# A change to a kernel

A Trainium2 kernel in raw Bass. Each change is traced through the code before it is run; then its result is given, and at the end why.

## The inputs

From the reference program:

~~~python
D_MODEL = 1024
BATCH = 1
SEQ = 256
DEPTH = 2
HEAD_DIM = 64
N_HEADS_A = D_MODEL // (2 * HEAD_DIM)
N_HEADS_B = D_MODEL // (2 * HEAD_DIM)
N_HEADS_C = D_MODEL // (2 * HEAD_DIM)
A_WIDTH = N_HEADS_A * HEAD_DIM
B_WIDTH = N_HEADS_B * HEAD_DIM
HYB_IN = 3 * A_WIDTH + 3 * B_WIDTH + N_HEADS_B
DIFF_QK = 2 * N_HEADS_C * HEAD_DIM
DIFF_V = N_HEADS_C * 2 * HEAD_DIM
D_FF = 2816
CONV_WIDTH = 3
ROPE_THETA = 10000.0
DILATED_PATTERNS = ((128, 1), (512, 4), (2048, 16))
BLOCK_Q = 128
NORM_EPS = 1e-6
SUBLN_EPS = 1e-5
N_EVEN = (DEPTH + 1) // 2
N_ODD = DEPTH // 2
CHUNK = 64
Q_BLOCK = 128
EPS = 1e-6
A_HEADS = 8
A_NOPE = 64
A_ROPE = 32
A_VDIM = 64
A_QLORA = 256
A_KVLORA = 128
B_HEADS = 4
B_DIM = 64
POOL_WINDOWS = (2, 4, 8, 16)
POOL_CH = 64
A_WIDTH_2 = A_HEADS * A_VDIM
B_WIDTH_2 = B_HEADS * B_DIM
C_WIDTH = len(POOL_WINDOWS) * POOL_CH
D_MIX = A_WIDTH_2 + B_WIDTH_2 + C_WIDTH
A_IN = A_QLORA + A_KVLORA + A_ROPE
B_IN = 3 * B_WIDTH_2
D_IN = A_IN + B_IN + C_WIDTH
def setup_inputs(seed=0):
    out = dict(first_inputs(seed))
    for name, value in second_inputs(seed + 1).items():
        if name != "x":
            out[name + "_2"] = value
    return out
def setup_inputs(seed=0):
    import zlib
    import numpy as np
    out = dict(_drawn_inputs(seed))
    spreads = {}
    factors = {'q_norm_g_2': 5.3,
     'kv_norm_g_2': 3.049,
     'final_g_2': 21.821,
     'pool_scale_2': 2.824,
     'b_group_2': 15.222}
    for name, (base, spread) in spreads.items():
        noise = np.random.default_rng([zlib.crc32(name.encode()), seed]).standard_normal(out[name].shape)
        drawn = base * np.exp(spread * noise) if base else spread * noise
        out[name] = __import__('jax').numpy.asarray(drawn.astype(out[name].dtype))
    for name, factor in factors.items():
        out[name] = (out[name] * factor).astype(out[name].dtype)
    return out
~~~

## The kernel

This version passes the check below. Parts that the changes do not touch are left out, as marked.

~~~python
import math
import numpy as np
import concourse.bass as bass
from concourse import mybir
from contextlib import ExitStack
F32 = mybir.dt.float32
F32R = mybir.dt.float32r
ALU = mybir.AluOpType
ACT = mybir.ActivationFunctionType
AX = mybir.AxisListType
P = 128
S = 256
NT = S // P
D = 1024
KT = D // P
HD = 64
DFF = 2816
FT = DFF // P
NFB = FT // 2
# ... lines 20 to 26 left out
AHEAD = 2
# ... lines 28 to 31 left out
MLA_QK = 96
MLA_SCALE = float(MLA_QK) ** -0.5
G0W, G1W, G2W = 416, 512, 512
C_FB = 0
C_HYB = 1
C_HYB_OUT = C_HYB + 12
C_FFN = [C_HYB_OUT + 4, 0]
C_DIFF = C_FFN[0] + 3 * NFB
# ... lines 40 to 55 left out
SMALL, SMALL_N = _columns([
# ... lines 57 to 59 left out
CONST, CONST_N = _columns([
# ... lines 61 to 65 left out
MLA_BANKS = (2, 0)
# ... lines 67 to 69 left out
T_L0, T_L0O, T_F0, T_L1, T_L1O, T_F1 = range(6)
def t_layer(l, j):
    return 6 + 4 * l + j
def build(nc, x, stream, small, const, fgain, out):
    es = ExitStack()
    with es:
# ... lines 76 to 88 left out
        qT = sb("qT", [P, 8, S])
        kT = sb("kT", [P, 8, S])
# ... lines 91 to 97 left out
        sm = sb("scores_masked", [P, 2, 384])
        probs = sb("probs", [P, 4, 384])
        pr, prT = probs[:, 0:2, :], probs[:, 2:4, :]
# ... lines 101 to 103 left out
        zm, sw = sb("stick_z", [P, 4, 384]), probs
        mla_tok = (qk_tok[:, :, 0:384], c_tok)
# ... lines 106 to 141 left out
        B = [es.enter_context(nc.psum_tensor(f"bank{i}", [P, 512], F32)) for i in range(8)]
# ... lines 143 to 152 left out
        qk_tok_ready, qk_tr, qkT_ready, v_ready = map(sem, ("qk_tok_ready", "qk_transposed", "qkT_ready", "v_ready"))
        rope_ready = sem("rope_ready")
        f_z, f_neg, f_ln, negc_ready = map(sem, ("forget_z_ready", "forget_neg_ready", "forget_ln_ready", "neg_c_ready"))
        s_done, nm_ready, p_ready, p_tr, pT_ready, pv_done, o_done = map(sem, (
# ... lines 157 to 173 left out
        z_done, na_ready, nexp_ready, ln_ready, sp_ready, cum_done, d_ready, a_ready, spv_done = map(sem, (
# ... lines 175 to 180 left out
        def cs(name, a=0, b=None):
            lo, hi = CONST[name]
            return con[:, lo + a:hi if b is None else lo + b]
        def ps(name, a=0, b=None):
            lo, hi = SMALL[name]
            return sml[:, lo + a:hi if b is None else lo + b]
        ident = cs("ident")
# ... lines 188 to 209 left out
        def _(pool):
# ... lines 211 to 228 left out
            for j in range(8):
# ... lines 230 to 232 left out
                nc.gpsimd.tensor_tensor(hrs[:, cols], msq[:, cols], cs("minus_half", 0, 2), ALU.pow).then_inc(hrs_ready, 1)
            rms()
            rms()
            for l in range(LAYERS):
# ... lines 237 to 240 left out
                nc.gpsimd.tensor_tensor(crs[:, :], msq[:, 4:8], cs("minus_half", 0, 4), ALU.pow).then_inc(c_rstd_ready, 1)
# ... lines 242 to 251 left out
        def _(act):
# ... lines 253 to 258 left out
            def split(c, off=0):
                if isinstance(off, int) and c + RING * off >= NCHUNK:
                    return
                u = c % RING
                act.wait_ge(chunk_in[u], (off + c // RING) * 16 + 16)
                if c >= RING or not isinstance(off, int):
                    act.wait_ge(chunk_used, off * RING + (c - RING + 1))
                n = WIDTH.get(c, CH) // 2
                for half in range(2):
                    cols = slice(half * n, half * n + n)
                    nc.scalar.activation(wh[:, u, cols], raw[:, u, cols], ACT.Copy).then_inc(w_high, 1)
            def rms(additions, by_half=False):
                order = [(t, half) for half in range(2) for t in range(NT)] if by_half else \
                    [(t, half) for t in range(NT) for half in range(2)]
                for i, (t, half) in enumerate(order):
# ... lines 274 to 278 left out
                    ins = nc.scalar.activation(tok[:, t, cols], h[:, t, cols], ACT.Square, scale=float(D) ** -0.5,
# ... lines 280 to 282 left out
            def high(q, dst, gain, free):
                act.wait_ge(chunk_used, free) if free else None
                nk = dst.shape[1]
                for b in range(T_BANKS[q]):
                    act.wait_ge(t_done, T_BASE[q] + b + 1)
                    for k in range(2 * b, min(2 * b + 2, nk)):
                        ins = nc.scalar.activation(dst[:, k, :], B[4 + b][:, (k % 2) * S:(k % 2) * S + S], ACT.Copy,
                                                   scale=gain(k))
                    ins.then_inc(t_high, 1)
            def one(k):
                return cs("ones", 0, 1)
            def qkT_copy(n, dst, tile, rows=P):
                for t in range(NT):
                    act.wait_ge(qk_tr, 2 * n + t + 1)
                    nc.scalar.activation(dst[0:rows, tile:tile + 4, t * P:(t + 1) * P],
                                         B[6 + t][0:rows, :].rearrange("p (a s) -> p a s", a=4), ACT.Copy)\
                        .then_inc(qkT_ready, 1)
            def copy_v(c, banks, at, src=None):
# ... lines 301 to 308 stand in the diff
                    for t, lo, hi in ((0, 0, 128), (1, 128, 384)):
                        ins = nc.scalar.activation(pr[:, a % 2, lo:hi], sm[:, a % 2, lo:hi], ACT.Exp,
                                                   bias=nmax[:, a, t:t + 1], scale=-1.0,
                                                   accum_out=den[:, a, t:t + 1])
                    ins.then_inc(p_ready, 1)
                    if between is not None:
                        between(a)
            def head_squares(a):
                if a % 2 and a >= 3:
                    j = (a - 3) // 2
                    act.wait_ge(o_done, 16 + 2 * j + 2)
                    for t in range(NT):
                        ins = nc.scalar.activation((rope_a, rope_b)[j // 4][:, t, (j % 4) * P:(j % 4 + 1) * P],
# ... lines 322 to 334 stand in the diff
            def plain(c0, n):
                for c in range(c0, c0 + n):
                    split(c + AHEAD)
            def glu(l):
                c0 = C_FFN[l]
                nc_b, nc_w = SMALL["conv_b"][0] + l * FT, SMALL["conv_w"][0] + l * 3 * FT
                def tile(f, fi, u, c, off, lookahead):
# ... lines 342 to 346 left out
                    nc.scalar.activation(conv[:, u, :], B[4 + u][:, 0:S], ACT.Identity, bias=bcol,
                                         scale=wcol).then_inc(conv_init, 1)
                    if lookahead is not None:
# ... lines 350 to 352 left out
                def high_part(fi, u, buf, free):
                    act.wait_ge(hid_ready, fi + 1)
                    if free is not None:
# ... lines 356 to 358 left out
                plain(c0, 1)
                tile(0, f0, 0, c0, 0, c0 + 1 + AHEAD)
# ... lines 361 to 363 left out
                with act.Fori(0, (NFB - 1) // 2) as i:
                    for j in range(2):
                        c = c0 + 2 + 3 * j
                        for u in range(2):
                            fi = i * 4 + (f0 + 2 + 2 * j + u)
                            f = i * 4 + (2 + 2 * j + u)
                            if u == 0:
                                split(c + AHEAD, i * 2)
                            tile(f, fi, u, c + u, i * 2, c + 1 + AHEAD if u == 0 else None)
# ... lines 373 to 375 left out
            def moe(l):
                c0 = C_LAYER[l] + C_MOE
                e0, g0 = l * NE, l * NG
                def gathered(g):
                    for b in range(2):
                        act.wait_ge(gx_done, 2 * (g0 + g) + b + 1)
                        for k in range(4 * b, 4 * b + 4):
                            ins = nc.scalar.activation(xh[:, k, (g % 2) * P:(g % 2 + 1) * P],
                                                       B[2 + b][:, (k % 4) * P:(k % 4 + 1) * P], ACT.Copy,
                                                       scale=ps("norm2_g", l * KT + k, l * KT + k + 1))
# ... lines 386 to 395 left out
                def turn(i, c, off, end=False, extra=None):
                    split(c + AHEAD, off)
                    if extra is not None:
                        extra()
                    high_part(i + e0)
                    split(c + 1 + AHEAD, off)
                    silu(i + (e0 + 1), c + 1, off)
                    if not end:
                        split(c + 2 + AHEAD, off)
# ... lines 405 to 412 left out
                nc.scalar.activation(rw[:, 13, 0:2], rw[:, 12, 0:2], ACT.Exp).then_inc(r_exp2, 1)
# ... lines 414 to 424 left out
                for g in range(NG):
# ... lines 426 to 429 left out
                    turn(EG * g + 2, c + 6, 0, False, None if end else lambda: gathered(g + 1))
                    with act.Fori(3, EG - 1 - end) as i:
                        turn(i + EG * g, c, i)
                    turn(EG * (g + 1) - 1 - end, c + 3 * (EG - 1 - end), 0, end)
# ... lines 434 to 437 left out
                split(c0 + 3 * NE - 2 + AHEAD)
                split(c0 + 3 * NE - 1 + AHEAD)
                result(NG - 1, c0 + 3 * NE - 1)
                with act.If(overflow):
                    turn_is = over_turn[l]
                    act.wait_ge(turn_is, 2)
                    for k in range(KT):
                        nc.scalar.activation(x_over[:, k, :], B[2 + k // 4][:, (k % 4) * P:(k % 4 + 1) * P], ACT.Copy,
                                             scale=ps("norm2_g", l * KT + k, l * KT + k + 1))
# ... lines 447 to 462 left out
            split(AHEAD)
            act.wait_ge(chunk_used, C_FB + 1)
            nc.scalar.activation(f_w[0], B[2][0:8, 0:S], ACT.Identity,
                                 bias=sml[0:8, SMALL["b_f"][0]:SMALL["b_f"][1]]).then_inc(f_z, 1)
            act.wait_ge(f_neg, 1)
# ... lines 468 to 474 stand in the diff
            high(T_F0, xh, lambda k: ps("ffn_g", k, k + 1), C_FFN[0])
            split(C_FFN[0] - 1 + AHEAD)
            glu(0)
            rms(2)
# ... lines 479 to 486 stand in the diff
            rms(3, True)
            high(T_F1, xh, lambda k: ps("ffn_g", KT + k, KT + k + 1), C_FFN[1])
            split(C_FFN[1] - 1 + AHEAD)
            glu(1)
            rms(4)
            for l in range(LAYERS):
# ... lines 493 to 495 left out
                plain(c0, 2)
# ... lines 497 to 502 left out
                plain(c0 + 2, 2)
# ... lines 504 to 506 left out
                plain(c0 + 4, 2)
                copy_v(c0 + 5, 0, 512)
                def stick(function, first, n, ready, done, x, **kw):
                    for i in range(first, first + n):
                        act.wait_ge(ready, 4 * l + i + 1)
                        nc.scalar.activation(x[:, i, :], x[:, i, :], function, **kw).then_inc(done, 1)
                def mla_plain(i, at, with_v):
                    first = MLA_BANKS[i % 2]
                    act.wait_ge(*((mla_group, 2 * l + i // 2 + 1) if i % 2 == 0 else (chunk_used, c0 + C_UQ + i // 2 + 1)))
                    act.wait_ge(qk_tr, 2 * (n + at) + 2)
                    for t in range(NT):
                        src = B[first + t][:, 0:512 if with_v else 384].rearrange("p (a d) -> p a d", a=4)
                        if with_v:
                            nc.scalar.activation(v[:, t, 256 * (i % 2):256 * (i % 2) + 256].rearrange("p (a d) -> p a d", a=4),
                                                 src[:, :, HD:2 * HD], ACT.Copy).then_inc(v_ready, 1)
                        nc.scalar.activation(mla_tok[i % 2][:, t, :].rearrange("p (a d) -> p a d", a=4)[:, :, 0:HD],
                                             src[:, :, 0:HD], ACT.Copy).then_inc(mla_q_copied, 1)
                stick(ACT.Exp, 0, 2, na_ready, nexp_ready, sw)
                mla_plain(0, 0, False)
                mla_plain(1, 0, False)
                stick(ACT.Exp, 2, 2, na_ready, nexp_ready, sw)
                qkT_copy(n + 1, qT, 0, MLA_QK)
                stick(ACT.Ln, 0, 4, nexp_ready, ln_ready, sw, bias=1.0)
                mla_plain(2, 1, True)
# ... lines 531 to 549 stand in the diff
                plain(c0 + C_OUT2, 3)
                rms(6 + 2 * l, True)
                high(t_layer(l, 3), xh, lambda k: ps("norm2_g", l * KT + k, l * KT + k + 1), c0 + C_ROUTER)
                split(c0 + C_ROUTER - 1 + AHEAD)
                plain(c0 + C_ROUTER, 1)
                act.wait_ge(r_sub, l + 1)
                nc.scalar.activation(rw[:, 2, 0:8], rw[:, 1, 0:8], ACT.Exp).then_inc(r_exp, 1)
# ... lines 557 to 559 left out
        def _(dve):
# ... lines 561 to 566 left out
            def split(c, off=0):
                if isinstance(off, int) and c + RING * off >= NCHUNK:
                    return
                u = c % RING
                n = WIDTH.get(c, CH) // 2
                for half in range(2):
                    cols = slice(half * n, half * n + n)
                    dve.wait_ge(w_high, off * (2 * RING) + (2 * c + half + 1))
                    ins = tt(wl[:, u, cols], raw[:, u, cols], wh[:, u, cols].bitcast(F32), ALU.subtract)
                ins.then_inc(w_low, 1)
            def plain(c0, n):
                for c in range(c0, c0 + n):
                    split(c + AHEAD)
# ... lines 580 to 586 left out
            def low(q, dst, hi, gain):
                nk = dst.shape[1]
                for b in range(T_BANKS[q]):
                    dve.wait_ge(t_high, T_BASE[q] + b + 1)
                    for k in range(2 * b, min(2 * b + 2, nk)):
                        ins = stt(dst[:, k, :], B[4 + b][:, (k % 2) * S:(k % 2) * S + S], gain(k),
                                  hi[:, k, :].bitcast(F32), ALU.mult, ALU.subtract)
                    ins.then_inc(t_low, 1)
            def one(k):
                return cs("ones", 0, 1)
            def rope(n, c, banks, cos, sin):
                dve.wait_ge(chunk_used, c + 1)
                for t in range(NT):
                    src = B[banks + t][:, :].rearrange("p (a d) -> p a d", a=8)
                    co = cs(cos, t * HD, (t + 1) * HD).unsqueeze(1).broadcast_to([P, 8, HD])
                    si = cs(sin, t * HD, (t + 1) * HD).unsqueeze(1).broadcast_to([P, 8, HD])
# ... lines 603 to 610 left out
            def scaled(n, c, banks, parts):
                dve.wait_ge(chunk_used, c + 1)
                for t in range(NT):
                    dve.wait_ge(qk_tr, 2 * (n - 1) + t + 1)
# ... lines 615 to 635 stand in the diff
                        link(ts(rden[:, a, :], rden[:, a, :], lamb[:, 6:7], None, ALU.mult))
                    dve.wait_ge(pv_done, first + a + 1)
                    for t in range(NT):
                        z = B[4 + a % 2][:, t * dv:(t + 1) * dv]
                        col = (a // 2 if diff else a) * dv
                        o = tok[:, t, col:col + dv]
                        if diff and a % 2:
                            ins = stt(o, z, rden[:, a, t:t + 1], o, ALU.mult, ALU.add)
                        else:
# ... lines 645 to 661 stand in the diff
                    dve.wait_ge(hrs_ready, j + 1)
                    for t in range(NT):
                        o = tok[:, t, j * P:(j + 1) * P]
# ... lines 665 to 668 left out
            def add_bank(t, half, c):
                if c is None:
# ... lines 671 to 676 left out
            def out_projection(c0):
                split(c0 + AHEAD)
                split(c0 + 1 + AHEAD)
                for half in range(2):
                    add_bank(0, half, None)
                    add_bank(1, half, c0 + 2 * half + 1)
                    if half == 0:
                        split(c0 + 2 + AHEAD)
# ... lines 685 to 781 left out
            def moe(l):
# ... lines 783 to 800 left out
                def turn(e, c, off, weight, end=False, extra=None):
                    split(c + AHEAD, off)
                    if extra is not None:
                        extra()
                    low_part(e)
                    split(c + 1 + AHEAD, off)
                    hidden(e + 1, weight)
                    if not end:
                        split(c + 2 + AHEAD, off)
# ... lines 810 to 868 left out
            split(AHEAD)
            for j in range(2):
                lo = SMALL["lam"][0] + 2 * j * HD
                link(nc.vector.tensor_tensor_reduce(lamw[:, :], sml[:, lo:lo + HD], sml[:, lo + HD:lo + 2 * HD], 1.0, 0.0,
# ... lines 873 to 878 left out
            dve.wait_ge(f_ln, 1)
            dve.wait_ge(f_neg, 1)
            link(tt(f_w[5], f_w[4], f_w[3], ALU.add))
# ... lines 882 to 891 stand in the diff
                if g < 2:
                    rope(n, c, banks, *(("cos_q", "sin_q"), ("cos_k", "sin_k"))[g])
                else:
# ... lines 895 to 902 stand in the diff
            normed(1)
            low(T_F0, xl, xh, lambda k: ps("ffn_g", k, k + 1))
            split(C_FFN[0] - 1 + AHEAD)
            glu(0)
            normed(2)
            low(T_L1, xl, xh, lambda k: ps("attn_g", KT + k, KT + k + 1))
# ... lines 909 to 916 stand in the diff
            normed(3)
            low(T_F1, xl, xh, lambda k: ps("ffn_g", KT + k, KT + k + 1))
            split(C_FFN[1] - 1 + AHEAD)
            glu(1)
            gained(4, 1)
            for l in range(LAYERS):
# ... lines 923 to 926 left out
                plain(c0, 4)
                dve.wait_ge(c_rstd_ready, l + 1)
                for t in range(NT):
# ... lines 930 to 932 left out
                    tt(rope_a[:, t, 0:32], kr, cs("cos_m", 32 * t, 32 * t + 32), ALU.mult)
                    tt(rope_b[:, t, 0:16], kr[:, 16:32], cs("sin_m", 32 * t, 32 * t + 16), ALU.mult)
                    link(tt(rope_b[:, t, 16:32], kr[:, 0:16], cs("sin_m", 32 * t + 16, 32 * t + 32), ALU.mult))
                    tt(kr_tok[:, t, :], rope_a[:, t, 0:32], rope_b[:, t, 0:32], ALU.add).then_inc(c_tok_ready, 1)
                scaled(n, c0 + 3, 2, [(0, 256, HD ** -0.5), (256, 512, 1.0)])
                low(t_layer(l, 1), cl, ch, lambda k: ps("c_g", l * 3 + k, l * 3 + k + 1))
                def stick_masked(first):
                    for i in range(first, first + 2):
                        dve.wait_ge(z_done, 4 * l + i + 1)
                        link(tt(zm[:, i, :], B[4 + i % 2][:, 0:384], cs("strict"), ALU.add))
                        stt(sw[:, i, :], zm[:, i, :], -1.0, zm[:, i, :], ALU.mult, ALU.min).then_inc(na_ready, 1)
                def mla_rotated(i):
                    first = MLA_BANKS[i]
                    for t in range(NT):
                        dve.wait_ge(mla_q_copied, 8 * l + 2 * i + t + 1)
                        src = B[first + t][:, 0:384].rearrange("p (a d) -> p a d", a=4)
                        a = rope_a[:, t, 0:128].rearrange("p (a d) -> p a d", a=4)
                        b = rope_b[:, t, 0:128].rearrange("p (a d) -> p a d", a=4)
                        co = cs("cos_m", 32 * t, 32 * t + 32).unsqueeze(1).broadcast_to([P, 4, 32])
                        si = cs("sin_m", 32 * t, 32 * t + 32).unsqueeze(1).broadcast_to([P, 4, 32])
# ... lines 953 to 955 left out
                        tt(mla_tok[i][:, t, :].rearrange("p (a d) -> p a d", a=4)[:, :, 64:96], a, b, ALU.add)\
                            .then_inc(qk_tok_ready, 1)
                def mla_shared(i):
                    for t in range(NT):
                        dve.wait_ge(mla_q_copied, 8 * l + 4 + 2 * i + t + 1)
                        nc.vector.tensor_copy(mla_tok[i][:, t, :].rearrange("p (a d) -> p a d", a=4)[:, :, 64:96],
                                              kr_tok[:, t, :].unsqueeze(1).broadcast_to([P, 4, 32]))\
                            .then_inc(qk_tok_ready, 1)
                def stick_minus(first):
                    for i in range(first, first + 2):
                        dve.wait_ge(cum_done, 4 * l + i + 1)
                        tt(zm[:, i, :], zm[:, i, :], B[4 + i % 2][:, 0:384], ALU.subtract).then_inc(d_ready, 1)
                split(c0 + 4 + AHEAD)
                split(c0 + 5 + AHEAD)
# ... lines 970 to 973 left out
                for i in range(4):
                    dve.wait_ge(ln_ready, 4 * l + i + 1)
                    stt(sw[:, i, :], zm[:, i, :], 0.0, sw[:, i, :], ALU.max, ALU.add).then_inc(sp_ready, 1)
# ... lines 977 to 980 left out
                def other_outputs(a):
                    if a == 6:
                        dve.wait_ge(pool_y, l + 1)
                        scale = ps("pool_scale", l * 256, l * 256 + 256).unsqueeze(1).broadcast_to([P, NT, 256])
# ... lines 985 to 991 stand in the diff
                split(c0 + C_OUT2 + 1)
                out_projection(c0 + C_OUT2)
                normed(6 + 2 * l)
                low(t_layer(l, 3), xl, xh, lambda k: ps("norm2_g", l * KT + k, l * KT + k + 1))
                split(c0 + C_ROUTER - 1 + AHEAD)
                plain(c0 + C_ROUTER, 1)
# ... lines 998 to 1000 left out
        def _(pe):
# ... lines 1002 to 1006 left out
            def group(c0, n, banks, width, q=None, done=None):
                kt = KT // n
                for j in range(n):
                    u = (c0 + j) % RING
                    pe.wait_ge(w_low, c0 + j + 1)
                    for t in range(NT):
                        for kk in range(kt):
                            k = j * kt + kk
                            if q is not None and t == 0 and k % 2 == 0:
# ... lines 1016 to 1019 left out
                        if done is not None and j == n - 1 and t < NT - 1:
# ... lines 1021 to 1023 left out
            def narrow(c, width, o, q):
                u = c % RING
                pe.wait_ge(w_low, c + 1)
                for k in range(KT):
                    lo = k * width
                    if k % 2 == 0:
                        pe.wait_ge(t_low, T_BASE[q] + k // 2 + 1)
                    ins = product(o[0:width, 0:S], wh[:, u, lo:lo + width], wl[:, u, lo:lo + width], xh[:, k, :], xl[:, k, :],
# ... lines 1032 to 1036 left out
            def normed_transposes(q):
# ... lines 1038 to 1040 left out
                for t in range(NT):
                    for b in range(T_BANKS[q]):
                        if t and b % 2 == 0:
                            pe.wait_ge(tok_ready, n + 2 + b // 2)
                        for k in (2 * b, 2 * b + 1):
                            at = (k % 2) * S + t * P
                            ins = nc.tensor.transpose(B[4 + b][:, at:at + P], tok[:, t, k * P:(k + 1) * P], ident)
                        if t:
                            ins.then_inc(t_done, 1)
            def transposes(q, src, need, nk=KT, sem=None):
                pe.wait_ge(tok_ready if sem is None else sem, need)
                for b in range(T_BANKS[q]):
                    for k in range(2 * b, min(2 * b + 2, nk)):
                        for t in range(NT):
                            at = (k % 2) * S + t * P
                            ins = nc.tensor.transpose(B[4 + b][:, at:at + P], src[:, t, k * P:(k + 1) * P], ident)
# ... lines 1057 to 1059 left out
            def qk_transposes(n, width=P, src=qk_tok):
                for t in range(NT):
                    pe.wait_ge(qk_tok_ready, 2 * n + t + 1)
                    if n:
                        pe.wait_ge(qkT_ready, 2 * (n - 1) + t + 1)
                    for j in range(4):
# ... lines 1066 to 1072 stand in the diff
                    if g in (2, 3):
                        pe.wait_ge(qk_tok_ready, 2 * (n0 + g - 2) + 2)
                    if g in (4, 5):
                        pe.wait_ge(qk_tok_ready, 2 * (n0 + g - 2) + 2)
                    b = 2 * (g % 2)
# ... lines 1078 to 1088 stand in the diff
                        ins = mm(o[:, lo:hi], q[:, t * P:(t + 1) * P], k[:, 0:hi - lo], start=True, stop=f is None)
                        if f is not None:
                            ins = mm(o[:, lo:hi], f, f_w[4][:, 0:hi - lo], start=False, stop=True)
                    ins.then_inc(s_done, 1)
                def turn(a):
                    pe.wait_ge(p_ready, first + a + 1)
# ... lines 1095 to 1101 stand in the diff
                    if a >= 2:
                        pe.wait_ge(o_done, first + a - 1)
                    z = B[4 + a % 2]
                    pt = prT[:, a % 2, :]
# ... lines 1106 to 1124 stand in the diff
                              bank_done))
            def clear():
                for i in range(4):
                    mm(B[i][:, :], zero[:, 0:P], zero[:, :], start=True, stop=False, skip_group_check=True)
            def down(c, off, buf, last):
                u = c % RING
                pe.wait_ge(w_low, off * RING + (c + 1))
                for t in range(NT):
                    for half in range(2):
                        for k in range(2):
                            lo = k * D + half * 512
                            ins = product(B[2 * half + t][:, :], gh[:, buf, k, t * P:(t + 1) * P],
                                          gl[:, buf, k, t * P:(t + 1) * P], wh[:, u, lo:lo + 512], wl[:, u, lo:lo + 512],
# ... lines 1138 to 1141 left out
            def glu(l):
                c0 = C_FFN[l]
                f0 = l * FT
                def up(fi, u, c, off, q=None):
                    if u is not None and (not isinstance(off, int) or c >= c0 + 2):
# ... lines 1147 to 1149 left out
                    for g in range(2):
                        for k in range(KT):
                            lo = k * 2 * P + g * P
                            if q is not None and g == 0 and k % 2 == 0:
                                pe.wait_ge(t_low, T_BASE[q] + k // 2 + 1)
                            ins = product(B[4 + u][:, g * S:(g + 1) * S], wh[:, s, lo:lo + P], wl[:, s, lo:lo + P],
# ... lines 1156 to 1169 left out
            def moe(l):
# ... lines 1171 to 1217 left out
                def down_sums(e, c, off, last):
# ... lines 1219 to 1221 left out
                    for half in range(2):
                        for k in range(2):
                            lo = k * D + half * 512
# ... lines 1225 to 1229 left out
                def turn(e, c, off, g, last=False, first=None):
                    up(e + 1, c, off, g, lambda: turn_hid(e))
                    if first is not None:
                        if first:
                            pe.wait_ge(ys_ready, 2 * (g0 + first))
                        clear_sums()
                    down_sums(e, c + 2, off, last)
# ... lines 1237 to 1243 left out
                mm(o[:, 136:140], cs("ones"), hot[1], start=False, stop=True).then_inc(place_done, 1)
# ... lines 1245 to 1279 left out
                with pe.If(overflow):
# ... lines 1281 to 1287 left out
                    for t in range(NT):
                        nc.tensor.transpose(B[6][:, t * P:(t + 1) * P], pick[:, t, 0, :], ident)
# ... lines 1290 to 1293 left out
                    with pe.Fori(0, EG) as e:
# ... lines 1295 to 1302 left out
                        for k in range(2):
                            ins = nc.tensor.transpose(B[6][:, k * P:(k + 1) * P], hid[:, 0, k * P:(k + 1) * P], ident)
# ... lines 1305 to 1307 left out
                        for half in range(2):
                            for k in range(2):
                                lo = k * D + half * 512
                                ins = mm(B[half][:, :], hid_over[:, k * P:(k + 1) * P], chunk_over[:, lo:lo + 512],
# ... lines 1312 to 1321 left out
            toks = [0]
            def tokens_ready():
                toks[0] += 2
# ... lines 1325 to 1349 stand in the diff
            glu(1)
            for l in range(LAYERS):
                c0 = C_LAYER[l]
                n = 8 + 5 * l
                vr = 8 + 6 * l
# ... lines 1355 to 1358 left out
                for j in group(c0 + 4, 2, [B[0][:, :], B[1][:, :]], G2W):
                    if j == 0:
                        transposes(t_layer(l, 1), c_tok, 2 * l + 2, 3, c_tok_ready)
                        qk_transposes(n)
                ready(t_layer(l, 1))
                def stick_scores(first):
                    for i in range(first, first + 2):
# ... lines 1366 to 1368 left out
                        r = (i % 2) * HD
                        q, k = sT[r:r + HD, i // 2, :], sT[r:r + HD, 2 + i // 2, :]
                        mm(b[:, 0:S], k[:, 0:P], q, start=True, stop=True)
                        mm(b[:, S:384], k[:, P:S], q[:, P:S], start=True, stop=True).then_inc(z_done, 1)
                def stick_sums(first):
                    for i in range(first, first + 2):
                        pe.wait_ge(sp_ready, 4 * l + i + 1)
                        if i >= 2:
                            pe.wait_ge(d_ready, 4 * l + i - 1)
                        o = B[4 + i % 2]
                        mm(o[:, 0:S], cs("upper"), sw[:, i, 0:S], start=True, stop=False, skip_group_check=True)
                        mm(o[:, P:S], cs("ones"), sw[:, i, S:384], start=False, stop=True, skip_group_check=True)
                        mm(o[:, S:384], cs("upper"), sw[:, i, S:384], start=True, stop=True, skip_group_check=True)\
                            .then_inc(cum_done, 1)
                def latent_q(g):
                    u = (c0 + C_UQ) % RING
                    for t in range(NT):
                        for k in range(2):
                            lo = k * 768 + g * 384
                            ins = product(B[MLA_BANKS[g] + t][:, 0:384], ch[:, k, t * P:(t + 1) * P],
                                          cl[:, k, t * P:(t + 1) * P], wh[:, u, lo:lo + 384], wl[:, u, lo:lo + 384],
                                          k == 0, k == 1)
                    ins.then_inc(chunk_used if g else mla_group, 1)
                def latent_kv(g):
                    u = (c0 + C_UKV) % RING
                    pe.wait_ge(qk_tok_ready, 2 * (n + 1 + g) + 2)
                    for t in range(NT):
                        lo = g * 512
                        ins = product(B[MLA_BANKS[g] + t][:, :], ch[:, 2, t * P:(t + 1) * P], cl[:, 2, t * P:(t + 1) * P],
                                      wh[:, u, lo:lo + 512], wl[:, u, lo:lo + 512], True, True)
# ... lines 1399 to 1402 left out
                pe.wait_ge(qkT_ready, 2 * n + 2)
                stick_scores(0)
                pe.wait_ge(v_ready, vr + 2)
                latent_q(1)
                stick_scores(2)
                qk_transposes(n + 1, MLA_QK, mla_tok[0])
                pe.wait_ge(w_low, c0 + C_UKV + 1)
                latent_kv(0)
                qk_transposes(n + 2, MLA_QK, mla_tok[1])
                latent_kv(1)
# ... lines 1413 to 1421 stand in the diff
                            o = B[6 + g // 2][0:HD, (g % 2) * S:(g % 2 + 1) * S]
                            col = 768 + g * HD
                            mm(o, v[:, 0, col:col + HD], cs("pool", g * 384, g * 384 + S), start=True, stop=False,
                               skip_group_check=True)
                            ins = mm(o[:, P:S], v[:, 1, col:col + HD], cs("pool", g * 384 + S, (g + 1) * 384),
                                     start=False, stop=True, skip_group_check=True)
                        ins.then_inc(pool_d, 1)
                    if a == 3:
                        pe.wait_ge(pool_dT, l + 1)
                        for t in range(NT):
                            for g in range(4):
                                lo = SMALL["pool_w"][0] + (l * 4 + g) * HD
                                at = t * S + g * HD
                                ins = mm(B[6][:, at:at + HD], dT[:, g, t * P:(t + 1) * P], sml[0:HD, lo:lo + HD],
                                         start=True, stop=True)
                        ins.then_inc(pool_y, 1)
                        for i in range(4):
                            pe.wait_ge(a_ready, 4 * l + i + 1)
                            lo, col = i * HD, 512 + i * HD
                            z0, z1 = (B[7][:, t * S + lo:t * S + lo + HD] for t in range(NT))
                            mm(z0, zm[:, i, 0:P], v[:, 0, col:col + HD], start=True, stop=True)
# ... lines 1443 to 1450 stand in the diff
                n = NG + NE
                narrow(c0 + C_ROUTER, n, B[0], t_layer(l, 3))
                pe.wait_ge(r_biased, l + 1)
                for t in range(NT):
                    ins = nc.tensor.transpose(B[0][:, S + t * n:S + (t + 1) * n], rT[:, t * P:(t + 1) * P], ident[0:n, 0:n])
# ... lines 1456 to 1465 left out
def _constants():
    f = np.float32
    con = np.zeros((P, CONST_N), f)
    def put(name, a):
        lo, hi = CONST[name]
        con[0:a.shape[0], lo:hi] = a.reshape(a.shape[0], hi - lo)
    i = np.arange(P)
    put("ident", np.eye(P, dtype=f))
# ... lines 1474 to 1480 left out
    put("dilated", packed(np.where(count > 0, np.log(np.maximum(count, 1)), NEG).astype(f)))
    put("causal", packed(np.where(lag >= 0, 0.0, NEG).astype(f)))
    put("chunked", packed(np.where(s // 64 <= t // 64, 0.0, NEG).astype(f)))
# ... lines 1484 to 1523 left out
        for lo, hi in groups:
# ... lines 1525 to 1546 left out
        c0 = C_LAYER[l]
# ... lines 1548 to 1560 left out
def _small(a):
    small = np.zeros((P, SMALL_N), np.float32)
    def put(name, part):
        lo, hi = SMALL[name]
# ... lines 1565 to 1598 left out
~~~

## The check

Each version is built for the chip and then run in the instruction-level simulator with its race detector on. The run must end, and the outputs must be finite and agree with the reference within bounds. A version can fail by a data race, a semaphore race, a deadlock, NaN or inf, wrong values, a read of memory that it has not written, or a refusal by the build. The simulator fills memory that was never written with NaN and refuses most reads of bytes that still belong to an earlier tile.

## Change 1, to the kernel above

~~~diff
--- before.py
+++ after.py
@@ -301,8 +301,8 @@
                 act.wait_ge(chunk_used, c + 1)
                 for t in range(NT):
                     nc.scalar.activation(v[:, t, at:at + 512], B[banks + t][:, :], ACT.Copy).then_inc(v_ready, 1)
-            def softmaxes(first, n, between=None):
-                for a in range(n):
+            def softmaxes(first, heads, between=None):
+                for a in heads:
                     act.wait_ge(nm_ready, first + a + 1)
                     if a >= 2:
                         act.wait_ge(p_tr, first + a - 1)
@@ -322,13 +322,15 @@
                                                    tok[:, t, j * P:(j + 1) * P], ACT.Square,
                                                    accum_out=hss[:, 2 * j + t:2 * j + t + 1])
                     ins.then_inc(hss_ready, 1)
-            def projections(c0, qk_first, attention):
+            def projections(c0, qk_first, first):
                 for g in range(6):
                     c = c0 + 2 * g
                     split(c + AHEAD)
                     if 1 <= g <= 4:
                         n = qk_first + g - 1
                         qkT_copy(n, (qT, kT)[(g - 1) % 2], 4 * ((g - 1) // 2))
+                    if g == 5:
+                        softmaxes(first, (0, 1))
                     split(c + 1 + AHEAD)
                     if g >= 4:
                         copy_v(c + 1, 2 * (g % 2), 512 * (g - 4))
@@ -468,7 +470,7 @@
             link(nc.scalar.activation(f_w[2], f_w[1], ACT.Exp))
             nc.scalar.activation(f_w[3], f_w[2], ACT.Ln, bias=1.0).then_inc(f_ln, 1)
             projections(C_HYB, 0, 0)
-            softmaxes(0, 16)
+            softmaxes(0, range(2, 16))
             high(T_L0O, xh, one, C_HYB_OUT)
             plain(C_HYB_OUT, 3)
             rms(1, True)
@@ -479,8 +481,8 @@
             high(T_L1, xh, lambda k: ps("attn_g", KT + k, KT + k + 1), C_DIFF)
             act.wait_ge(lam_sum, 1)
             nc.scalar.activation(lamb[:, 2:4], lamb[:, 0:2], ACT.Exp).then_inc(lam_exp, 1)
-            projections(C_DIFF, 4, 0)
-            softmaxes(16, 16, head_squares)
+            projections(C_DIFF, 4, 16)
+            softmaxes(16, range(2, 16), head_squares)
             head_squares(17)
             high(T_L1O, xh, lambda k: gain_sub[:, 0:1], C_DIFF_OUT)
             plain(C_DIFF_OUT, 3)
@@ -531,19 +533,17 @@
                 qkT_copy(n + 2, qT, 4, MLA_QK)
                 mla_plain(3, 2, True)
                 qkT_copy(n + 3, kT, 0, MLA_QK)
+                softmaxes(32 + 8 * l, (0, 1))
                 qkT_copy(n + 4, kT, 4, MLA_QK)
+                stick(ACT.Exp, 0, 4, d_ready, a_ready, zm)
                 def other_mixers(a):
-                    if a == 0:
-                        stick(ACT.Exp, 0, 2, d_ready, a_ready, zm)
-                    if a == 1:
-                        stick(ACT.Exp, 2, 2, d_ready, a_ready, zm)
                     if a == 2:
                         act.wait_ge(pool_d, l + 1)
                         for j in range(2):
                             ins = nc.scalar.activation(dT[:, 2 * j:2 * j + 2, :],
                                                        B[6 + j][0:HD, :].rearrange("p (g s) -> p g s", g=2), ACT.Copy)
                         ins.then_inc(pool_dT, 1)
-                softmaxes(32 + 8 * l, 8, other_mixers)
+                softmaxes(32 + 8 * l, range(2, 8), other_mixers)
                 split(c0 + C_OUT2)
                 split(c0 + C_OUT2 + 1)
                 high(t_layer(l, 2), xh, one, c0 + C_OUT2)
@@ -615,21 +615,21 @@
                     for a, b, f in parts:
                         ins = ts(qk_tok[:, t, a:b], B[banks + t][:, a:b], f, None, ALU.mult)
                     ins.then_inc(qk_tok_ready, 1)
-            def attention(first, n, masks, scale, dv, diff, between=None):
+            def attention(first, n, masks, scale, dv, diff, between=None, score_bank=0, turned_bank=6):
                 def scores(a):
                     dve.wait_ge(s_done, first + a + 1)
                     if a >= 2:
                         dve.wait_ge(p_ready, first + a - 1)
                     for t, lo, hi in ((0, 0, 128), (1, 128, 384)):
                         ins = nc.vector.tensor_tensor_reduce(
-                            sm[:, a % 2, lo:hi], B[a % 2][:, lo:hi], cs(masks(a), lo, hi), -scale, 3e38,
+                            sm[:, a % 2, lo:hi], B[score_bank + a % 2][:, lo:hi], cs(masks(a), lo, hi), -scale, 3e38,
                             ALU.add, ALU.min, nmax[:, a, t:t + 1])
                     ins.then_inc(nm_ready, 1)
                 def probs(a):
                     dve.wait_ge(p_tr, first + a + 1)
                     if a >= 2:
                         dve.wait_ge(pv_done, first + a - 1)
-                    nc.vector.tensor_copy(prT[:, a % 2, :], B[2 + a % 2][:, 0:384]).then_inc(pT_ready, 1)
+                    nc.vector.tensor_copy(prT[:, a % 2, :], B[turned_bank + a % 2][:, 0:384]).then_inc(pT_ready, 1)
                 def outputs(a):
                     link(nc.vector.reciprocal(rden[:, a, :], den[:, a, :]))
                     if diff and a % 2:
@@ -645,17 +645,20 @@
                             ins = ts(o, z, rden[:, a, t:t + 1], None, ALU.mult)
                     ins.then_inc(o_done, 1)
                     dve.wait_ge(o_done, first + a + 1)
-                scores(0)
-                scores(1)
-                probs(0)
-                for a in range(n):
-                    if a + 2 < n:
-                        scores(a + 2)
-                    if a + 1 < n:
-                        probs(a + 1)
-                    outputs(a)
-                    if between is not None:
-                        between(a)
+                def start():
+                    scores(0)
+                    scores(1)
+                def rest():
+                    probs(0)
+                    for a in range(n):
+                        if a + 2 < n:
+                            scores(a + 2)
+                        if a + 1 < n:
+                            probs(a + 1)
+                        outputs(a)
+                        if between is not None:
+                            between(a)
+                return start, rest
             def head_norms(a):
                 if a % 2 and a >= 3:
                     j = (a - 3) // 2
@@ -882,10 +885,13 @@
             link(nc.vector.memset(f_w[2], 1.0))
             nc.vector.tensor_tensor_scan(f_w[4], f_w[2], f_w[5], 0.0, ALU.mult, ALU.add)\
                 .then_inc(negc_ready, 1)
-            def projections(c0, qk_first, kinds):
+            def projections(c0, qk_first, kinds, start):
                 for g in range(6):
                     c = c0 + 2 * g
-                    plain(c, 2)
+                    split(c + AHEAD)
+                    if g == 5:
+                        start()
+                    split(c + 1 + AHEAD)
                     if g < 4:
                         kinds(g, qk_first + g, c + 1, 2 * (g % 2))
             def kinds0(g, n, c, banks):
@@ -895,8 +901,9 @@
                     scaled(n, c, banks, [(0, 512, HD ** -0.5 if g == 2 else 1.0)])
             def kinds1(g, n, c, banks):
                 rope(n, c, banks, *(("cos_q", "sin_q"), ("cos_k", "sin_k"))[g % 2])
-            projections(C_HYB, 0, kinds0)
-            attention(0, 16, lambda a: "dilated" if a < 8 else "causal", 1.0, HD, False)
+            start, rest = attention(0, 16, lambda a: "dilated" if a < 8 else "causal", 1.0, HD, False)
+            projections(C_HYB, 0, kinds0, start)
+            rest()
             nc.vector.engine_nop().then_inc(tok_ready, 2)
             low(T_L0O, xl, xh, one)
             out_projection(C_HYB_OUT)
@@ -909,8 +916,9 @@
             dve.wait_ge(lam_exp, 1)
             link(tt(lamb[:, 5:6], lamb[:, 3:4], lamb[:, 2:3], ALU.subtract))
             link(ts(lamb[:, 6:7], lamb[:, 5:6], -LAM_INIT, None, ALU.add))
-            projections(C_DIFF, 4, kinds1)
-            attention(16, 16, lambda a: "causal", 1.0, P, True, head_norms)
+            start, rest = attention(16, 16, lambda a: "causal", 1.0, P, True, head_norms)
+            projections(C_DIFF, 4, kinds1, start)
+            rest()
             head_norms(17)
             low(T_L1O, xl, xh, lambda k: gain_sub[:, 0:1])
             out_projection(C_DIFF_OUT)
@@ -985,7 +993,9 @@
                         tt(tok[:, :, 768:1024], B[6][:, :].rearrange("p (t d) -> p t d", t=NT), scale, ALU.mult)
                         dve.wait_ge(spv_done, l + 1)
                         nc.vector.tensor_copy(tok[:, :, 512:768], B[7][:, :].rearrange("p (t d) -> p t d", t=NT))
-                attention(32 + 8 * l, 8, lambda a: "chunked", MLA_SCALE, HD, False, other_outputs)
+                start, rest = attention(32 + 8 * l, 8, lambda a: "chunked", MLA_SCALE, HD, False, other_outputs, 2, 0)
+                start()
+                rest()
                 nc.vector.engine_nop().then_inc(tok_ready, 2)
                 split(c0 + C_OUT2)
                 low(t_layer(l, 2), xl, xh, one)
@@ -1066,7 +1076,7 @@
                         ins = nc.tensor.transpose(B[6 + t][0:width, j * P:(j + 1) * P],
                                                   src[:, t, j * width:(j + 1) * width], ident)
                     ins.then_inc(qk_tr, 1)
-            def projections(c0, n0, q):
+            def projections(c0, n0, q, start):
                 for g in range(6):
                     if g == 1:
                         pe.wait_ge(f_z, 1)
@@ -1078,11 +1088,15 @@
                     for j in group(c0 + 2 * g, 2, [B[b][:, :], B[b + 1][:, :]], 512, q if g == 0 else None):
                         if j == 0 and 1 <= g <= 4:
                             qk_transposes(n0 + g - 1)
-            def attention(first, n, operands, v_of, dv, forget=None, between=None):
+                        if j == 0 and g == 5:
+                            pe.wait_ge(qkT_ready, 2 * (n0 + 4))
+                            pe.wait_ge(v_ready, n0 + 2)
+                            start()
+            def attention(first, n, operands, v_of, dv, forget=None, between=None, score_bank=0, turned_bank=6):
                 def scores(a):
                     if a >= 2:
                         pe.wait_ge(nm_ready, first + a - 1)
-                    o = B[a % 2]
+                    o = B[score_bank + a % 2]
                     q, k = operands(a)
                     f = forget(a) if forget else None
                     for lo, hi, t in ((0, 128, 0), (128, 384, 1)):
@@ -1095,7 +1109,7 @@
                     if a >= 2:
                         pe.wait_ge(pT_ready, first + a - 1)
                     for j in range(3):
-                        ins = nc.tensor.transpose(B[2 + a % 2][:, j * P:(j + 1) * P], pr[:, a % 2, j * P:(j + 1) * P], ident)
+                        ins = nc.tensor.transpose(B[turned_bank + a % 2][:, j * P:(j + 1) * P], pr[:, a % 2, j * P:(j + 1) * P], ident)
                     ins.then_inc(p_tr, 1)
                 def values(a):
                     pe.wait_ge(pT_ready, first + a + 1)
@@ -1106,19 +1120,22 @@
                     mm(z[:, 0:dv], pt[:, 0:P], v_of(a, 0), start=True, stop=True)
                     mm(z[:, dv:2 * dv], pt[:, P:2 * P], v_of(a, 0), start=True, stop=False)
                     mm(z[:, dv:2 * dv], pt[:, 2 * P:3 * P], v_of(a, 1), start=False, stop=True).then_inc(pv_done, 1)
-                scores(0)
-                scores(1)
-                if between is not None:
-                    between(-1)
-                turn(0)
-                for a in range(n):
-                    if a + 2 < n:
-                        scores(a + 2)
+                def start():
+                    scores(0)
+                    scores(1)
+                def rest():
                     if between is not None:
-                        between(a)
-                    if a + 1 < n:
-                        turn(a + 1)
-                    values(a)
+                        between(-1)
+                    turn(0)
+                    for a in range(n):
+                        if a + 2 < n:
+                            scores(a + 2)
+                        if between is not None:
+                            between(a)
+                        if a + 1 < n:
+                            turn(a + 1)
+                        values(a)
+                return start, rest
             def out_projection(c0, q):
                 for half in range(2):
                     run(group(c0 + 2 * half, 2, [B[2 * half][:, :], B[2 * half + 1][:, :]], 512, None if half else q,
@@ -1325,25 +1342,28 @@
                 return toks[0]
             normed_transposes(T_L0)
             narrow(C_FB, 8, B[2], T_L0)
-            projections(C_HYB, 0, None)
             def head_rows(a):
                 r = (a % 2) * HD
                 return qT[r:r + HD, a // 2, :], kT[r:r + HD, a // 2, :]
-            pe.wait_ge(qkT_ready, 8)
-            pe.wait_ge(negc_ready, 1)
+            def hybrid_heads(a):
+                if a == 8:
+                    pe.wait_ge(negc_ready, 1)
+                return head_rows(a)
+            start, rest = attention(0, 16, hybrid_heads, lambda a, t: v[:, t, a * HD:(a + 1) * HD], HD,
+                                    lambda a: ident[0:8, a - 8:a - 7].broadcast_to([8, P]) if a >= 8 else None)
+            projections(C_HYB, 0, None, start)
             pe.wait_ge(v_ready, 4)
-            attention(0, 16, head_rows, lambda a, t: v[:, t, a * HD:(a + 1) * HD], HD,
-                      lambda a: ident[0:8, a - 8:a - 7].broadcast_to([8, P]) if a >= 8 else None)
+            rest()
             pe.wait_ge(const_in, 16)
             transposes(T_L0O, tok, tokens_ready())
             out_projection(C_HYB_OUT, T_L0O)
             normed_transposes(T_F0)
             glu(0)
             normed_transposes(T_L1)
-            projections(C_DIFF, 4, T_L1)
-            pe.wait_ge(qkT_ready, 16)
+            start, rest = attention(16, 16, head_rows, lambda a, t: v[:, t, (a // 2) * P:(a // 2 + 1) * P], P)
+            projections(C_DIFF, 4, T_L1, start)
             pe.wait_ge(v_ready, 8)
-            attention(16, 16, head_rows, lambda a, t: v[:, t, (a // 2) * P:(a // 2 + 1) * P], P)
+            rest()
             transposes(T_L1O, tok, tokens_ready())
             out_projection(C_DIFF_OUT, T_L1O)
             normed_transposes(T_F1)
@@ -1413,9 +1433,6 @@
                 stick_sums(0)
                 qk_transposes(n + 3, MLA_QK, mla_tok[0])
                 stick_sums(2)
-                qk_transposes(n + 4, MLA_QK, mla_tok[1])
-                pe.wait_ge(qkT_ready, 2 * (n + 5))
-                pe.wait_ge(v_ready, vr + 6)
                 def other_mixers(a):
                     if a == -1:
                         for g in range(4):
@@ -1443,8 +1460,16 @@
                             mm(z1, zm[:, i, P:S], v[:, 0, col:col + HD], start=True, stop=False)
                             ins = mm(z1, zm[:, i, S:384], v[:, 1, col:col + HD], start=False, stop=True)
                         ins.then_inc(spv_done, 1)
-                attention(32 + 8 * l, 8, lambda a: (qT[0:MLA_QK, a, :], kT[0:MLA_QK, a, :]),
-                          lambda a, t: v[:, t, a * HD:(a + 1) * HD], HD, None, other_mixers)
+                def latent_heads(a):
+                    if a in (0, 4):
+                        pe.wait_ge(qkT_ready, 2 * (n + (4 if a == 0 else 5)))
+                    return qT[0:MLA_QK, a, :], kT[0:MLA_QK, a, :]
+                start, rest = attention(32 + 8 * l, 8, latent_heads, lambda a, t: v[:, t, a * HD:(a + 1) * HD], HD, None,
+                                        other_mixers, 2, 0)
+                start()
+                qk_transposes(n + 4, MLA_QK, mla_tok[1])
+                pe.wait_ge(v_ready, vr + 6)
+                rest()
                 transposes(t_layer(l, 2), tok, tokens_ready())
                 out_projection(c0 + C_OUT2, t_layer(l, 2))
                 normed_transposes(t_layer(l, 3))
~~~

### Trace

1. Hunks in order.
   - ACT `softmaxes` takes a list of heads.
   - ACT `projections` runs heads 0 and 1 at g == 5. The callers pass first = 0 and 16, and the rest is `range(2, 16)`.
   - ACT latent layer: `softmaxes(32 + 8 * l, (0, 1))` goes between `qkT_copy(n + 3, ...)` and `qkT_copy(n + 4, ...)`. The four `stick(ACT.Exp, 0, 4, d_ready, a_ready, zm)` follow.
   - DVE `attention` is split into `start` and `rest`, with `score_bank` (0, latent 2) and `turned_bank` (6, latent 0). `start()` runs at g == 5, or just before `rest()` in latent layers.
   - PE gets the same split. `start()` sits after j == 0 of group 5, with waits on qkT_ready and v_ready. The negc_ready wait moves into `hybrid_heads`.
   - PE latent layer: `qk_transposes(n + 4, ...)` moves after `start()`. The wait `qkT_ready, 2 * (n + 5)` moves into `latent_heads` at a == 4.

2. Can the scores of heads 0 and 1 overwrite B[0], B[1] while g = 4 values are still being copied? Group 4 uses b = 0, and ACT reads it in `copy_v(c + 1, 0, 0)`, which adds 2 to v_ready. PE waits `v_ready, n0 + 2`, which is 2 for hybrid and 6 for diff (4 + 2). It also waits `qkT_ready, 2 * (n0 + 4)`, 8 and 16, the totals after the fourth pair. Both counts cover every earlier reader, and group 5 accumulates in banks 2 and 3, so open accumulation groups do not share a bank.

3. Does the early start deadlock?
   - In the loops `off = i * 2` covers 6 chunks and a MoE turn covers 3, so RING is 3.
   - Group 5 j = 1 needs w_low of chunk c0+11. Both ACT and DVE split it at g = 4 (`split(c + 1 + AHEAD)`, c = c0+8).
   - At g = 5 ACT splits c0+12 (chunk_used at least c0+10, reached by group 4), then waits nm_ready. DVE splits c0+12, then waits s_done. PE reaches `start()` once ACT has done the g = 4 copies, which come earlier in ACT's order.
   - Split c0+13 needs chunk_used c0+11, which is group 5's j = 0. The yield and increment lines of `group` are left out, but the order printed holds no cycle.

4. Turned banks 6 and 7 in hybrid and diff: the last `qkT_copy` from B[6], B[7] is covered by the qkT_ready wait before `start()`. `turn(a)` for a >= 2 waits `pT_ready, first + a - 1`, matching the DVE read of `B[turned_bank + a % 2]`. The later `transposes(T_L0O, ...)` into banks 4..7 comes after `values(15)`, which waits for pT_ready 16, and after tok_ready.

5. negc_ready: heads 0..7 pass forget None, so f_w[4] is first read at a = 8. `scores` calls `operands(a)` before its matmuls, and `hybrid_heads(8)` waits there.

6. Latent layer, scores in B[2], B[3]. `latent_kv(0)` wrote them (MLA_BANKS[0] = 2), and ACT `mla_plain(2, 1, True)` reads them. `latent_heads(0)` waits `qkT_ready, 2 * (n + 4)`, raised by `qkT_copy(n + 3)`, which follows both `mla_plain(2)` and `mla_plain(3)` on ACT. The Trainium skill gives ScalarE a strict FIFO, so those reads precede it.

7. Does ACT's early probability write hit `sw`, which is `probs`? `pr` is sw[:, 0:2], read by `stick_sums(0)`. ACT waits nm_ready, which DVE raises after s_done, which PE raises after `stick_sums(2)`. The skill has MATMULs completing in program order, so the sums are finished before the overwrite.

8. Turned banks 0, 1 in the latent layer: `mla_plain(3)` reads them. PE waits `v_ready, vr + 6` before `rest()`. With vr = 8 + 6l, each layer adds 2 (copy_v) + 2 + 2, so the count is exact for the copies into `v`; the last read of B[1] in `mla_plain(3)` comes after them and is covered by the `qkT_ready, 2 * (n + 4)` wait of `latent_heads(0)` in `start()`.

9. Banks 6 and 7 in the latent layer. PE order is now `start()`, `qk_transposes(n + 4, MLA_QK, mla_tok[1])`, `pe.wait_ge(v_ready, vr + 6)`, `rest()`.
   - `qk_transposes(n + 4)` writes `B[6 + t][0:96, j * P:(j + 1) * P]` for t = 0, 1 and j = 0..3, so all 512 columns. It raises qk_tr to 2(n+4)+2.
   - ACT reads them back in `qkT_copy(n + 4, kT, 4, MLA_QK)`: `B[6 + t][0:rows, :]`, rows = 96, raising qkT_ready to 2(n+5).
   - `rest()` first calls `between(-1)`. For g = 0..3, `other_mixers(-1)` takes `o = B[6 + g // 2][0:HD, ...]` and issues `mm(o, v[:, 0, col:col + HD], ..., start=True, ...)`: B[6] for g = 0, 1 and B[7] for g = 2, 3, partitions 0..63, all columns.

   What orders these writes after the ACT read? The removed `pe.wait_ge(qkT_ready, 2 * (n + 5))` did. The new wait on that value is in `latent_heads(4)`, called by `scores(4)` in the a = 2 trip of `rest`, after `between(-1)`.

10. Do other waits stand in? For l = 0, n = 8 and vr = 8.
    - `qk_transposes(12)` itself waits qkT_ready 2*11+t+1, only 24 at most. The ACT copy of pair 12 raises it to 25 and 26.
    - v_ready 14 comes from `mla_plain(3)`, which precedes `qkT_copy(11)` on ACT, hence also `qkT_copy(12)`.
    - No wait is printed inside the a == -1 branch up to the first `mm`. The diff ends at `for g in range(4):` and the following printed line is `o = B[6 + g // 2]`.
    - The next PE wait, p_ready in `turn(0)`, comes after the pool matmuls, and ACT's probabilities for heads 0 and 1 also precede `qkT_copy(12)`.

    So nothing orders the write after the read, on any schedule.

11. How likely is an overlap? ACT must finish two softmaxes, including the wait for DVE masking, before the copy. PE needs only four transposes per t, so it may overwrite the transposed keys before ACT reads them. Heads 4..7 would then use wrong keys. The skill also says accesses by two engines to one bank and quadrant at once raise PSUM_COLLISION.

12. Remaining places. The four sticks need d_ready 4l+1..4l+4, and DVE can raise all four without heads 2 and up; lines 977 to 980, where `stick_minus` is called, are left out. a_ready is read at a = 3, later than before in no harmful way. `pool_d` at a = 2 on ACT comes after the copy, but that does not protect the copy.

13. Weighing: the hybrid and diff starts hold. The fault is the moved qkT_ready wait: the pool matmuls into B[6], B[7] have no ordering against ACT's `qkT_copy(n + 4)` of those banks, in the first latent layer. Wrong values would follow, but the race detector should report the unordered PSUM accesses first. The forecast is a data race.

Verdict before the run: it fails with a data race (chance of passing: 3 in 100).

### Result

The version failed with a data race.

~~~text
PsumBankConflict: PSUM bank conflict (core 0): Activation READ(bank6) and the earlier PE WRITE(bank6) both use PSUM bank 6, partitions 0-31, and nothing orders them: the earlier instruction is PE instruction #4142 and engine Activation is only synchronized with PE instructions through #4134.
Prior Instruction I-9204 :  PE Matmult out=[dt.float32@bank6_set+384:[[512, 64], [1, 128]]] in=[dt.float32@const_sb_set+3216:[[4412, 128], [1, 128]], dt.float32@v_set+1856:[[2048, 128], [1, 64]]] start_tensor_calc=False stop_tensor_calc=True tile_size=(128, 64) tile_position=(0, 0) 
Current Instruction I-1959 : ACT Activation wait:S[qk_transposed]>=25 out=[dt.float32@kT_set+1024:[[2048, 96], [256, 4], [1, 128]]] in=[dt.float32@bank6_set:[[512, 96], [1, 512]], 0, 1, 0] func=ActivationFunctionType.Copy  update:S[qkT_ready]++1
~~~

## Why change 1 failed

Another version passed the same check. Against the failing version:

~~~diff
--- before.py
+++ after.py
@@ -1124,8 +1124,6 @@
                     scores(0)
                     scores(1)
                 def rest():
-                    if between is not None:
-                        between(-1)
                     turn(0)
                     for a in range(n):
                         if a + 2 < n:
@@ -1434,7 +1432,8 @@
                 qk_transposes(n + 3, MLA_QK, mla_tok[0])
                 stick_sums(2)
                 def other_mixers(a):
-                    if a == -1:
+                    if a == 0:
+                        pe.wait_ge(qkT_ready, 2 * (n + 5))
                         for g in range(4):
                             o = B[6 + g // 2][0:HD, (g % 2) * S:(g % 2 + 1) * S]
                             col = 768 + g * HD
~~~

In the latent layer, change 1 removes `pe.wait_ge(qkT_ready, 2 * (n + 5))`, which held PE before `attention` in the kernel that passed. Its replacement in `latent_heads` fires only at a == 4, in trip a = 2 of `rest()`.

For l = 0, n = 8. `qk_transposes(n + 4, MLA_QK, mla_tok[1])` fills B[6] and B[7]. After `v_ready, vr + 6` (14), which `mla_plain(3, 2, True)` already meets, `between(-1)` writes the pool matmuls into the same banks. ACT's `qkT_copy(n + 4, kT, 4, MLA_QK)` waits only `qk_tr` >= 2*12+0+1 = 25, the value in the message. I-9204 at bank6 +384 (256 + 128) is the g = 1 `o[:, P:S]` matmul. Its 64 partitions overlap the 96 that ACT reads. In ACT's order both softmaxes of heads 0 and 1 come before that copy.

The repair drops `between(-1)`, moves the block to `a == 0` and puts `pe.wait_ge(qkT_ready, 2 * (n + 5))` (26) before it. Only ACT's copies raise that semaphore, so this cures the race.

The rule comes from the code's missing order and the message. The PSUM page adds that unordered accesses by two engines to one bank and quadrant can collide, and here the keys of heads 4 to 7 can also be overwritten unread. A run on hardware can give wrong results too (not run).

The trace in hindsight. Steps 9 and 10 decided it: banks 6 and 7, the wait moved to a == 4, qkT_ready 24 against the needed 26, v_ready 14. All recount correctly, and the message names that same pair of accesses for l = 0.

Step 12 has one false phrase: a_ready is read "later than before". The branch `if a == 3:` is unchanged; it is the ACT stick block that moved. Nothing rested on the phrase.

Step 12 leaned on the left-out `stick_minus` calls, and step 3 on the left-out body of `group`. The later version that passed keeps both early starts, which settles those doubts in the simulator only. The trace named no second fault.

To carry over. When one wait before a block is narrowed and moved into a later callback, list every access that the old wait guarded, including unrelated work such as the pool matmuls that reuse the copied-out banks, and find the wait that now precedes each.
